# A change to a kernel

A Trainium2 kernel in Tile for eight cores. Each change is traced through the code before it is run; then its result is given, and at the end why.

## The inputs

From the reference program:

~~~python
D_MODEL = 1024
BATCH = 1
SEQ = 256
DEPTH = 1
MOBA_HEADS = 8
MOBA_HEAD_DIM = 64
MOBA_BLOCK = 256
MOBA_TOPK = 3
MOBA_Q_CHUNK = 64
DIFF_HEADS = 4
DIFF_HEAD_DIM = 64
ATTN_Q_BLOCK = 128
ROPE_THETA = 10000.0
N_GROUPS = 4
EXPERTS_PER_GROUP = 8
N_EXPERTS = N_GROUPS * EXPERTS_PER_GROUP
EXPERT_TOPK = 2
D_EXPERT = 512
NORM_EPS = 1e-6
NEG_INF = -1e30
MOBA_WIDTH = MOBA_HEADS * MOBA_HEAD_DIM
DIFF_QK_WIDTH = DIFF_HEADS * 2 * DIFF_HEAD_DIM
DIFF_V_WIDTH = DIFF_HEADS * 2 * DIFF_HEAD_DIM
_SEGMENTS = (MOBA_WIDTH, MOBA_WIDTH, MOBA_WIDTH, DIFF_QK_WIDTH, DIFF_QK_WIDTH, DIFF_V_WIDTH, D_MODEL, D_MODEL)
IN_WIDTH = sum(_SEGMENTS)
IN_SPLITS = tuple(int(s) for s in np.cumsum(_SEGMENTS)[:-1])
kernel_name = 'hybrid_moba_diffattn_hmoe_adaln'
_drawn_inputs = setup_float32
def setup_float32(seed: int = 0) -> dict:
    key = jax.random.key(0)
    ks = jax.random.split(key, 24)
    D = D_MODEL
    def nrm(k, shape, scale):
        return jax.random.normal(k, shape, jnp.float32) * scale
    return {
        'x': nrm(ks[0], (BATCH, SEQ, D), 1.0),
        'c': nrm(ks[1], (BATCH, D), 1.0),
        'w_ada': nrm(ks[2], (DEPTH, D, 6 * D), 0.5 * D ** -0.5),
        'b_ada': nrm(ks[3], (DEPTH, 6 * D), 0.02),
        'norm1_g': 1.0 + nrm(ks[4], (DEPTH, D), 0.02),
        'w_in': nrm(ks[5], (DEPTH, D, IN_WIDTH), D ** -0.5),
        'lambda_q1': nrm(ks[6], (DEPTH, DIFF_HEAD_DIM), 0.1),
        'lambda_k1': nrm(ks[7], (DEPTH, DIFF_HEAD_DIM), 0.1),
        'lambda_q2': nrm(ks[8], (DEPTH, DIFF_HEAD_DIM), 0.1),
        'lambda_k2': nrm(ks[9], (DEPTH, DIFF_HEAD_DIM), 0.1),
        'diff_subln_g': 1.0 + nrm(ks[10], (DEPTH, 2 * DIFF_HEAD_DIM), 0.02),
        'w_proj_moba': nrm(ks[11], (DEPTH, MOBA_WIDTH, D), MOBA_WIDTH ** -0.5),
        'w_proj_diff': nrm(ks[12], (DEPTH, DIFF_V_WIDTH, D), DIFF_V_WIDTH ** -0.5),
        'w_out': nrm(ks[13], (DEPTH, D, D), D ** -0.5),
        'norm2_g': 1.0 + nrm(ks[14], (DEPTH, D), 0.02),
        'w_group': nrm(ks[15], (DEPTH, D, N_GROUPS), D ** -0.5),
        'b_group': nrm(ks[16], (DEPTH, N_GROUPS), 0.01),
        'w_expert': nrm(ks[17], (DEPTH, D, N_EXPERTS), D ** -0.5),
        'b_expert': nrm(ks[18], (DEPTH, N_EXPERTS), 0.01),
        'w_gate': nrm(ks[19], (DEPTH, N_EXPERTS, D, D_EXPERT), D ** -0.5),
        'w_up': nrm(ks[20], (DEPTH, N_EXPERTS, D, D_EXPERT), D ** -0.5),
        'w_down': nrm(ks[21], (DEPTH, N_EXPERTS, D_EXPERT, D), D_EXPERT ** -0.5),
        'final_g': 1.0 + nrm(ks[22], (D,), 0.02),
    }
def setup_float32(seed=0):
    import zlib
    import numpy as np
    out = dict(_drawn_inputs(seed))
    spreads = {}
    factors = {'b_ada': 2.98,
     'norm1_g': 7.835,
     'lambda_q1': 64.0,
     'lambda_k1': 5.392,
     'lambda_q2': 4.232,
     'lambda_k2': 8.0,
     'diff_subln_g': 8.0,
     'norm2_g': 5.443,
     'b_group': 8.0,
     'b_expert': 8.0,
     'final_g': 8.065}
    for name, (base, spread) in spreads.items():
        noise = np.random.default_rng([zlib.crc32(name.encode()), seed]).standard_normal(out[name].shape)
        drawn = base * np.exp(spread * noise) if base else spread * noise
        out[name] = jnp.asarray(drawn.astype(out[name].dtype))
    for name, factor in factors.items():
        out[name] = (out[name] * factor).astype(out[name].dtype)
    return out
def setup_inputs():
    return {k: jnp.asarray(v).astype(jnp.bfloat16) for k, v in setup_float32(0).items()}
~~~

## The kernel

This version passes the check below. Parts that the changes do not touch are left out, as marked.

~~~python
import numpy as np
from concourse import mybir, bass
from concourse.masks import make_identity, make_causal_mask, make_upper_triangular
AX = ("core_a", "core_b", "hbm")
GROUPS = [list(range(8))]
f32 = mybir.dt.float32
f16 = mybir.dt.float16
bf = mybir.dt.bfloat16
ALU = mybir.AluOpType
ACTF = mybir.ActivationFunctionType
XAX = mybir.AxisListType.X
def input_shard_spec():
    return {
        "w_ada": (None, AX, None),
        "c": (None, AX),
        "w_gate": (None, AX, None, None),
        "w_up": (None, AX, None, None),
        "w_down": (None, AX, None, None),
    }
def bc(ap, axis, n):
    a = ap.unsqueeze(axis)
    shape = list(a.shape)
    shape[axis] = n
    return a.broadcast_to(shape)
def rope_consts():
    inv = 1.0 / (10000.0 ** (np.arange(0, 64, 2, dtype=np.float32) / 64))
    ang = np.arange(256, dtype=np.float32)[None, :] * inv[:, None].astype(np.float32)
    cos, sin = np.cos(ang), np.sin(ang)
    return np.stack([cos, sin], 1).astype(np.float32)
def kernel(tc, ins, outs):
    nc = tc.nc
    V, A, G, PE, SP = nc.vector, nc.scalar, nc.gpsimd, nc.tensor, nc.sync
    out = outs[0]
    def mm(o, l, r, s, e):
        return nc.tensor.matmul(o, l, r, start=s, stop=e)
    def exchange(pairs, **kw):
        with tc.collective(replica_groups=GROUPS, shared_outs=[d[:] for d, _ in pairs], sems=len(pairs)) as cc:
            incs = [cc.remote_dma_broadcast_einops(d[:], s[:], remote_sem=cc.sems[i], **kw) for i, (d, s) in enumerate(pairs)]
            for i, (d, s) in enumerate(pairs):
                cc.wait_inc(cc.sems[i], incs[i], acquire=[d[:]])
    with tc.sbuf_pool(name="sbo", bufs=1) as sbo, tc.sbuf_pool(name="sb", bufs=1) as sb, tc.psum_pool(name="ps", bufs=1) as ps:
        _n = [0]
        KB = 1024
        CAP, TOP = 64, 256
        place = {
            "wp": 0, "xg": 0, "ysp0": 4 * KB,  "ysp4": 6 * KB, "ysp6": 7 * KB, "yrp0": 8 * KB, "yrp4": 10 * KB, "yrp6": 11 * KB, "hid": 12 * KB, "fs": 14 * KB,
            "wo": 16 * KB, "ye0": 16 * KB, "ye1": 18 * KB, "sg": 20 * KB, "fo": 24 * KB, "Sg": 28 * KB, "Sw": 29 * KB, "SwT": 30 * KB,
            "hh": 32 * KB, "hl": 36 * KB, "mg": 32 * KB, "x2": 34 * KB, "h2": 35 * KB, "h2h": 36 * KB, "hs0": 37 * KB, "hs1": 38 * KB,
            "ada": 40 * KB, "weu3": 40 * KB, "H0": 48 * KB, "H1": 50 * KB,
            "xs": 53 * KB, "hf": 53 * KB, "weg3": 53 * KB,
            "wi": 61 * KB, "wed3": 61 * KB,
        }
        def T(shape, dt, name):
            _n[0] += 1
            if name in place:
                return sbo.tile(shape, dt, name=f"{name}_{_n[0]}", tag=f"{name}_{_n[0]}", offset=place[name])
            return sb.tile(shape, dt, name=f"{name}_{_n[0]}", tag=f"{name}_{_n[0]}")
        def P(tag, shape, dt=f32):
            _n[0] += 1
            return ps.tile(shape, dt, name=f"p{tag}_{_n[0]}", tag=tag)
        def after(x, *ys):
            for y in ys:
                tc.add_manual_dep(x.ins, y.ins.name, mybir.DependencyInfo(mybir.DependencyClass.NoSync, mybir.DependencyReason.DATA), reason="order")
# ... lines 64 to 66 left out
        V.memset(eps[:], 1e-6)
        def rsqrt(o, i, scale):
            A.activation(o, i, ACTF.Ln, scale=scale, bias=eps[:])
            A.activation(o, o, ACTF.Exp, scale=-0.5)
        chain = []
        def load(o, i, back=None):
            d = SP.dma_start(out=o, in_=i)
            if back:
                if len(chain) >= back:
                    tc.add_manual_dep(d.ins, chain[-back].ins.name, mybir.DependencyInfo(mybir.DependencyClass.Sync, mybir.DependencyReason.DATA), reason="pace")
                chain.append(d)
            return d
        win = ins["w_in"]
        crow = T([1, 128], bf, "crow")
        load(crow[:], ins["c"][:, :])
        ada = T([128, 6144], bf, "ada")
        load(ada[:, 0:2048], ins["w_ada"][0, :, 0:2048])
        xt = T([128, 2, 1024], bf, "xt")
        load(xt[:], ins["x"][0].rearrange("(a p) d -> p a d", p=128))
        vra = T([24, 128], bf, "vra")
        load(vra[0:16, :], ins["b_ada"][0, 0:2048].rearrange("(r p) -> r p", p=128))
        load(vra[16:24, :], ins["norm1_g"][0].rearrange("(r p) -> r p", p=128))
        ropes = T([32, 2, 256], f32, "ropes")
        load(ropes[:], nc.inline_tensor(rope_consts(), name="rope_tab")[:, :, :])
        wi = T([128, 8, 7, 64], bf, "wi")
        for j0, j1 in ((0, 4), (4, 8)):
            rows = win[0, 128 * j0:128 * j1, :].rearrange("(k p) c -> p k c", p=128)
            for i, sg_ in enumerate((0, 3, 1, 4, 2)):
                load(wi[:, j0:j1, i, :], rows[:, :, bass.ds(pid * 64 + 512 * sg_, 64)])
            load(wi[:, j0:j1, 5:7, :].rearrange("p k a c -> p k (a c)"), rows[:, :, bass.ds((pid // 2) * 128 + 2560, 128)])
        load(ada[:, 2048:4096], ins["w_ada"][0, :, 2048:4096], 3)
        vrb = T([57, 128], bf, "vrb")
        load(vrb[0:32, :], ins["b_ada"][0, 2048:6144].rearrange("(r p) -> r p", p=128))
        load(ada[:, 4096:6144], ins["w_ada"][0, :, 4096:6144], 3)
        load(vrb[32:40, :], ins["norm2_g"][0].rearrange("(r p) -> r p", p=128))
        load(vrb[40:41, :], ins["diff_subln_g"][:, :])
        wgt = T([128, 8, 256], bf, "wgt")
        load(wgt[:], win[0, :, bass.ds(pid * 256 + 3072, 256)].rearrange("(k p) c -> p k c", p=128), 3)
        lams = T([1, 4, 64], bf, "lams")
        xo = T([32, 1024], bf, "xo")
        rb = T([1, 36], bf, "rb")
        wrb = T([128, 8, 36], bf, "wrb")
        fgb = T([128, 2, 128], bf, "fgb")
        small = [(lams[:, i, :], ins[n][:, :]) for i, n in enumerate(("lambda_q1", "lambda_k1", "lambda_q2", "lambda_k2"))]
        small += [(xo[:], ins["x"][0, bass.ds(pid * 32, 32), :]), (rb[:, 0:4], ins["b_group"][:, :]), (rb[:, 4:36], ins["b_expert"][:, :])]
        small += [(wrb[:, :, 0:4], ins["w_group"][0].rearrange("(k p) c -> p k c", p=128)), (wrb[:, :, 4:36], ins["w_expert"][0].rearrange("(k p) c -> p k c", p=128))]
        small += [(fgb[32 * c:32 * c + 32], ins["final_g"][:].rearrange("(h c f) -> c h f", h=2, c=4)[c].partition_broadcast(32)) for c in range(4)]
        wp = T([128, 8, 1024], bf, "wp")
        wo = T([128, 8, 1024], bf, "wo")
        for h in range(16):
            n = ("w_proj_moba", "w_proj_diff", "w_out", "w_out")[h // 4]
            load((wp if h < 8 else wo)[:, h % 8, :], ins[n][0, 128 * (h % (8 if h >= 8 else 4)):128 * (h % (8 if h >= 8 else 4)) + 128], 4)
            if h < len(small):
                load(*small[h])
        weg, weu, wed = [], [], []
        def load_gu(e):
            weg.append(T([128, 8, 512], bf, f"weg{e}"))
            weu.append(T([128, 8, 512], bf, f"weu{e}"))
            for w, n in ((weg, "w_gate"), (weu, "w_up")):
                for h in range(4):
                    load(w[e][:, 2 * h:2 * h + 2, :], ins[n][0, e, 256 * h:256 * h + 256].rearrange("(k p) c -> p k c", p=128), 4)
        def load_down(e0):
            for e in (e0, e0 + 1):
                wed.append(T([128, 4, 1024], bf, f"wed{e}"))
            for h in range(2):
                for k in range(2):
                    for e in (e0, e0 + 1):
                        if e0 and h:
                            c = slice(512 + 256 * k, 768 + 256 * k)
                            load(wed[e][:, :, c], ins["w_down"][0, e, :, c].rearrange("(k p) c -> p k c", p=128), 4)
                        else:
                            load(wed[e][:, 2 * k:2 * k + 2, 512 * h:512 * h + 512], ins["w_down"][0, e, 256 * k:256 * k + 256, 512 * h:512 * h + 512].rearrange("(k p) c -> p k c", p=128), 4)
        load_gu(0)
        load_gu(1)
        load_down(0)
        load_gu(2)
        ident = T([128, 128], f32, "ident")
        make_identity(nc, ident[:])
        identb = T([128, 128], bf, "identb")
        G.tensor_copy(identb[:], ident[:])
        ones = T([128, 128], f32, "ones")
        G.memset(ones[:], 1.0)
        onesb = T([128, 1], bf, "onesb")
        G.memset(onesb[:], 1.0)
        cmask = T([128, 384], bf, "cmask")
        G.memset(cmask[:], 0.0)
        make_causal_mask(nc, cmask[:, 0:128], mask_val=-1e30)
        G.tensor_copy(cmask[:, 256:384], cmask[:, 0:128])
        identh = T([128, 128], f16, "identh")
        G.tensor_copy(identh[:], ident[:])
        ustr = T([128, 128], bf, "ustr")
        make_upper_triangular(nc, ustr[:], val=1.0, diag=False)
        uinc = T([128, 128], bf, "uinc")
        make_upper_triangular(nc, uinc[:], val=1.0, diag=True)
        iota_i = T([128, 64], mybir.dt.int32, "iota_i")
        G.iota(iota_i[:], pattern=[[1, 64]], base=1, channel_multiplier=0)
        iota = T([128, 64], f32, "iota")
        G.tensor_copy(iota[:], iota_i[:])
        qsum = T([128, 4, 32], f32, "qsum")
        V.tensor_reduce(qsum[:, 0, :], ident[:].rearrange("p (i t) -> p t i", i=4), XAX, ALU.add)
        for i in range(1, 4):
            G.tensor_copy(qsum[:, i, :], qsum[:, 0, :])
        perm = T([128, 128], f32, "perm")
        G.tensor_copy(perm[:].rearrange("p (h a c) -> p h a c", h=2, a=2)[:, :, 0, :], ident[:].rearrange("p (h a c) -> p h a c", h=2, a=2)[:, :, 1, :])
        G.tensor_copy(perm[:].rearrange("p (h a c) -> p h a c", h=2, a=2)[:, :, 1, :], ident[:].rearrange("p (h a c) -> p h a c", h=2, a=2)[:, :, 0, :])
        zerob = T([128, 512], bf, "zerob")
        G.memset(zerob[:], 0.0)
        rope = T([128, 2, 256], f32, "rope")
        for g in range(4):
            if g % 2:
                G.tensor_copy(rope[32 * g:32 * g + 32], ropes[:])
            else:
                G.tensor_copy(rope[32 * g:32 * g + 32, 0, :], ropes[:, 0, :])
                G.tensor_scalar(rope[32 * g:32 * g + 32, 1, :], ropes[:, 1, :], -1.0, None, ALU.mult)
        pcc = P("a", [128, 1], bf)
        nc.tensor.transpose(pcc[:], crow[:], identb[0:1, 0:1])
        cc_ = T([128, 1], f32, "cc_")
        V.tensor_copy(cc_[:], pcc[:])
        cc_ = cc_[:]
        ce = T([128, 1], f32, "ce")
        cexp = A.activation(ce[:], cc_, ACTF.Exp, scale=-1.0)
        V.tensor_scalar(ce[:], ce[:], 1.0, None, ALU.add)
        V.reciprocal(ce[:], ce[:])
        V.tensor_tensor(ce[:], ce[:], cc_, ALU.mult)
        chl = T([128, 2], f16, "chl")
        V.tensor_copy(chl[:, 0:1], ce[:])
        chl_done = V.tensor_tensor(chl[:, 1:2], ce[:], chl[:, 0:1], ALU.subtract)
        pwm = P("d", [128, 512])
        def warm(n, *prev):
            w = None
            for i in range(n):
                w2 = mm(pwm[:, 0:128], identb[:], identb[:], True, True)
                if w is None and prev:
                    after(w2, *prev)
                w = w2
            return w
        w1 = warm(14)
        def mods_part(c0, n, tag):
            pm = P(tag, [128, n, 2])
            for j in range(n):
                last = mm(pm[:, j, :], ada[:, 128 * (c0 + j):128 * (c0 + j) + 128], chl[:], True, True)
            s = T([128, n], f32, "mods")
            red = V.tensor_reduce(s[:], pm[:], XAX, ALU.add)
            g = T([128, 8, n], f32, "modg")
            exchange([(g, s)], repeat="R P F -> S P R F")
            return g, last, red
        def mods_sum(g, n, bias):
            m = T([128, n], f32, "modm")
            V.tensor_reduce(m[:], g[:].rearrange("p r c -> p c r"), XAX, ALU.add)
            V.tensor_tensor(m[:], m[:], bias, ALU.add)
            return m
        mg1, ml1, mr1 = mods_part(0, 16, "b")
        w2 = warm(40, ml1)
        pva = P("c", [128, 24], bf)
        after(nc.tensor.transpose(pva[:], vra[:], identb[0:24, 0:24]), w2)
        vca = T([128, 24], f32, "vca")
        vcopy = V.tensor_copy(vca[:], pva[:])
        ssq = T([128, 2], f32, "ssq")
        xs = T([128, 2, 1024], f32, "xs")
        xsT = [P(t, [128, 2, 256]) for t in "efgh"]
        after(A.activation(xs[:, 0, :], xt[:, 0, :], ACTF.Square, accum_out=ssq[:, 0:1]), cexp)
        after(V.scalar_tensor_tensor(xs[:, 1, :], xt[:, 1, :], 1.0, xt[:, 1, :], ALU.mult, ALU.mult, accum_out=ssq[:, 1:2]), mr1)
        r1 = T([128, 2], f32, "r1")
        rsqrt(r1[:], ssq[:], 1.0 / 1024)
        A.activation(xs[:, 0, :], xt[:, 0, :], ACTF.Copy, scale=r1[:, 0:1])
        after(vcopy, V.tensor_scalar(xs[:, 1, :], xt[:, 1, :], r1[:, 1:2], None, ALU.mult))
        for j in range(8):
            for a in range(2):
                nc.tensor.transpose(xsT[j // 2][:, j % 2, 128 * a:128 * a + 128], xs[:, a, 128 * j:128 * j + 128], ident[:])
        m1 = mods_sum(mg1, 16, vca[:, 0:16])
        sh1 = m1[:, 0:8]
        A1 = T([128, 8], f32, "A1")
        V.scalar_tensor_tensor(A1[:], m1[:, 8:16], 1.0, vca[:, 16:24], ALU.add, ALU.mult)
        hh = T([128, 8, 256], f16, "hh")
        hl = T([128, 8, 256], f16, "hl")
        hf = T([128, 8, 256], f32, "hf")
        QA, KA, V0, V1 = P("a", [128, 256]), P("b", [128, 256]), P("c", [128, 192]), P("d", [128, 192])
        for j in range(8):
            src = xsT[j // 2][:, j % 2, :]
            A.activation(hf[:, j, :], src, ACTF.Identity, bias=sh1[:, j:j + 1], scale=A1[:, j:j + 1])
            V.tensor_copy(hh[:, j, :], hf[:, j, :])
            (G if j % 3 == 2 else V).tensor_tensor(hl[:, j, :], hf[:, j, :], hh[:, j, :], ALU.subtract)
            for i, hx in enumerate((hh, hl)):
                s, e = (j == 0 and i == 0), (j == 7 and i == 1)
                mm(QA[:], wi[:, j, 0:2, :].rearrange("p a c -> p (a c)"), hx[:, j, :], s, e)
                mm(KA[:], wi[:, j, 2:4, :].rearrange("p a c -> p (a c)"), hx[:, j, :], s, e)
                wv = wi[:, j, 4:7, :].rearrange("p a c -> p (a c)")
                mm(V0[:], hx[:, j, 0:128], wv, s, e)
                qkv = mm(V1[:], hx[:, j, 128:256], wv, s, e)
        pg = [P("e", [128, 256]), None]
        def gates(j, ks, prev):
            for k in ks:
                for i, hx in enumerate((hh, hl)):
                    last = mm(pg[j][:], wgt[:, k, 128 * j:128 * j + 128], hx[:, k, :], k == 0 and i == 0, k == 7 and i == 1)
                    if k == ks[0] and i == 0:
                        after(last, prev)
            return last
        Q, K, Qs, Ks, tq, tk = [T([128, 256], f32, n) for n in ("Q", "K", "Qs", "Ks", "tq", "tk")]
        prot = P("g", [128, 2, 256])
        A.copy(Qs[:], QA[:])
        A.copy(Ks[:], KA[:])
        mm(prot[:, 0, :], perm[:], Qs[:], True, True)
        lastrot = mm(prot[:, 1, :], perm[:], Ks[:], True, True)
        V.tensor_tensor(Q[:], QA[:], rope[:, 0, :], ALU.mult)
        V.tensor_tensor(K[:], KA[:], rope[:, 0, :], ALU.mult)
        V.tensor_tensor(tq[:], prot[:, 0, :], rope[:, 1, :], ALU.mult)
        V.tensor_tensor(tk[:], prot[:, 1, :], rope[:, 1, :], ALU.mult)
        V.tensor_tensor(Q[:], Q[:], tq[:], ALU.add)
        V.tensor_tensor(K[:], K[:], tk[:], ALU.add)
        gates(0, range(8), lastrot)
        vs = [T([128, 256], f32, "vs") for _ in range(2)]
        for a, v in ((0, V0), (1, V1)):
            A.copy(vs[a][:, 0:64], v[:, 0:64])
            A.copy(vs[a][:, 64:256], v[:, 0:192])
        oT = []
        S_ = [P("a", [128, 384]), P("b", [128, 384])]
        for h in range(2):
            mm(S_[h][:], identb[:], cmask[:], True, False)
        for h in range(2):
            b0 = 64 * h
            S = S_[h]
            mm(S[:, 0:128], Q[b0:b0 + 64, 0:128], K[b0:b0 + 64, 0:128], False, False)
            smm = mm(S[:, 128:384], Q[b0:b0 + 64, 128:256], K[b0:b0 + 64, :], False, True)
        pvb = P("c", [128, 41], bf)
        after(nc.tensor.transpose(pvb[:], vrb[0:41, :], identb[0:41, 0:41]), smm)
        vcb = T([128, 41], f32, "vcb")
        V.tensor_copy(vcb[:], pvb[:])
        mg2, ml2, _ = mods_part(16, 32, "d")
        pg[1] = P("f", [128, 256])
        gates(1, range(5), ml2)
        PT_ = [P("c", [128, 384]), P("d", [128, 384])]
        for h in range(2):
            S = S_[h]
            mx = T([128, 2], f32, "mx")
            V.tensor_reduce(mx[:, 0:1], S[:, 0:128], XAX, ALU.max)
            V.tensor_reduce(mx[:, 1:2], S[:, 128:384], XAX, ALU.max)
            V.tensor_scalar(mx[:], mx[:], -0.125, None, ALU.mult)
            pr = T([128, 384], f32, "pr")
            sm = T([128, 2], f32, "sm")
            A.activation(pr[:, 0:128], S[:, 0:128], ACTF.Exp, bias=mx[:, 0:1], scale=0.125, accum_out=sm[:, 0:1])
            A.activation(pr[:, 128:384], S[:, 128:384], ACTF.Exp, bias=mx[:, 1:2], scale=0.125, accum_out=sm[:, 1:2])
            V.reciprocal(sm[:], sm[:])
            dg = T([128, 2, 128], f32, "dg")
            for a in range(2):
                dgl = V.tensor_scalar(dg[:, a, :], ident[:], sm[:, a:a + 1], None, ALU.mult)
            PT = PT_[h]
            for i in range(3):
                mm(PT[:, 128 * i:128 * i + 128], pr[:, 128 * i:128 * i + 128], dg[:, min(i, 1), :], True, True)
            pt = T([128, 384], f32, "pt")
            ptl = (A.copy if h else V.tensor_copy)(pt[:], PT[:])
            O = P("ab"[h], [128, 256])
            vsl = slice(128 * h, 128 * h + 128)
            mm(O[:, 0:128], vs[0][:, vsl], pt[:, 0:128], True, True)
            mm(O[:, 128:256], vs[0][:, vsl], pt[:, 128:256], True, False)
            oml = mm(O[:, 128:256], vs[1][:, vsl], pt[:, 256:384], False, True)
            o = T([128, 8, 32], f32, "o")
            ocp = A.copy(o[:], O[:].rearrange("p (s t) -> p s t", s=8))
            oT.append(o)
        load_gu(3)
        load_down(2)
        gates(1, range(5, 8), oml)
        m2 = mods_sum(mg2, 32, vcb[:, 0:32])
        g1, sh2, sc2, g2 = [m2[:, 8 * i:8 * i + 8] for i in range(4)]
        A2 = T([128, 8], f32, "A2")
        V.scalar_tensor_tensor(A2[:], sc2, 1.0, vcb[:, 32:40], ALU.add, ALU.mult)
        wr = T([128, 8, 36], f32, "wr")
        G.tensor_copy(wr[:], wrb[:])
        rb32 = T([1, 36], f32, "rb32")
        G.tensor_copy(rb32[:], rb[:])
        sh2b = T([128, 8, 32], f32, "sh2b")
        V.tensor_copy(sh2b[:], bc(sh2, 2, 32))
        pbias = P("e", [32, 36])
        mm(pbias[:], ones[0:1, 0:32], rb32[:], True, False)
        for j in range(8):
            mm(pbias[:], sh2b[:, j, :], wr[:, j, :], False, j == 7)
        biasr = T([32, 36], f32, "biasr")
        V.tensor_copy(biasr[:], pbias[:])
        gs = T([128, 8, 2, 32], f32, "gs")
        for j in range(2):
            A.activation(gs[:, :, j, :], pg[j][:].rearrange("p (s t) -> p s t", s=8), ACTF.Exp, scale=-1.0)
            V.tensor_scalar(gs[:, :, j, :], gs[:, :, j, :], 1e18, 1.0, ALU.min, ALU.add)
            A.activation(gs[:, :, j, :], gs[:, :, j, :], ACTF.Ln)
            A.activation(gs[:, :, j, :], gs[:, :, j, :], ACTF.Exp, scale=-1.0)
# ... lines 350 to 359 left out
        lp = T([1, 2, 64], f32, "lp")
        after(V.tensor_tensor(lp[:], lams[:, 0::2, :], lams[:, 1::2, :], ALU.mult), ptl)
        l2 = T([1, 2], f32, "l2")
        V.tensor_reduce(l2[:], lp[:], XAX, ALU.add)
        A.activation(l2[:], l2[:], ACTF.Exp)
        nlam = T([1, 1], f32, "nlam")
        V.tensor_tensor(nlam[:], l2[:, 1:2], l2[:, 0:1], ALU.subtract)
        V.tensor_scalar(nlam[:], nlam[:], -0.2, None, ALU.add)
        pl = P("c", [128, 1])
        mm(pl[:], ones[0:1, :], nlam[:], True, True)
# ... lines 370 to 419 left out
        for kh in range(2):
            for zh in range(2):
                for c in range(4):
                    cb = 4 * zh + c
                    for k in range(4 * kh, 4 * kh + 4):
                        for i, hx in enumerate((mh, ml)):
                            mm(pz[zh][:, c, :], wo[:, k, 128 * cb:128 * cb + 128], hx[:, k, :], False, kh == 1 and c == 3 and k == 7 and i == 1)
        x2 = T([128, 8, 32], f32, "x2")
        XA = T([128, 8, 32], f32, "XA")
# ... lines 429 to 432 left out
        for zh in range(2):
            c = slice(4 * zh, 4 * zh + 4)
            V.tensor_tensor(x2[:, c], pz[zh][:], bc(g1[:, c], 2, 32), ALU.mult)
            V.tensor_tensor(x2[:, c], x2[:, c], xT[:, c], ALU.add)
            A.activation(s2[:, c], x2[:, c], ACTF.Square)
            V.tensor_tensor(XA[:, c], x2[:, c], bc(A2[:, c], 2, 32), ALU.mult)
            A.copy(XAh[:, c], XA[:, c])
            for j in range(4 * zh, 4 * zh + 4):
                mm(pr_[:], XA[:, j, :], wr[:, j, :], j == 0, j == 7)
            for j in range(4 * zh, 4 * zh + 4):
                lastp2 = mm(p2[:], s2[:, j, :], ones[:, 0:1], j == 0, j == 7)
        r2 = T([32, 1], f32, "r2")
        A.activation(r2[:], p2[:], ACTF.Ln, scale=1.0 / 1024, bias=eps[0:32])
        A.activation(r2[:], r2[:], ACTF.Exp, scale=-0.5)
        pn = P("e", [32, 1024], f16)
        for j in range(8):
            lastpn = nc.tensor.transpose(pn[:, 128 * j:128 * j + 128], XAh[:, j, :], identh[:])
            if j == 0:
                after(lastpn, lastp2)
        px2 = P("f", [128, 2, 128])
        for h in range(2):
            wx = mm(px2[:, h, :], x2[:, 4 * h:4 * h + 4, :].rearrange("p c t -> p (c t)"), ident[:], True, True)
            after(wx, lastpn)
        pwm3 = P("d", [128, 512])
        for i in range(68):
            after(mm(pwm3[:, 0:128], identb[:], identb[:], True, True), wx)
        x2n = T([128, 2, 128], f32, "x2n")
        hs = [T([32, 512], f16, f"hs{i}") for i in range(2)]
        ws = T([32, 32], f16, "ws")
        lg = T([32, 36], f32, "lg")
        V.scalar_tensor_tensor(lg[:], pr_[:], r2[:], biasr[:], ALU.mult, ALU.add)
        ngm = T([32, 1], f32, "ngm")
        V.tensor_reduce(ngm[:], lg[:, 0:4], XAX, ALU.max, negate=True)
        gx = T([32, 4], f32, "gx")
        gsum = T([32, 1], f32, "gsum")
        A.activation(gx[:], lg[:, 0:4], ACTF.Exp, bias=ngm[:], accum_out=gsum[:])
        pen = T([32, 4], f32, "pen")
        V.tensor_scalar(pen[:], lg[:, 0:4], ngm[:], 0.0, ALU.add, ALU.is_lt)
        em = T([32, 32], f32, "em")
        V.scalar_tensor_tensor(em[:].rearrange("t (g e) -> t g e", g=4), bc(pen[:], 2, 8), -1e30, lg[:, 4:36].rearrange("t (g e) -> t g e", g=4), ALU.mult, ALU.add)
        m8 = T([32, 8], f32, "m8")
        V.max(m8[:], em[:])
        nm1 = T([32, 1], f32, "nm1")
        V.tensor_scalar(nm1[:], m8[:, 0:1], -1.0, None, ALU.mult)
        A.activation(hs[0][:], pn[:, 0:512], ACTF.Copy, scale=r2[:])
        ex = T([32, 32], f32, "ex")
        exi = A.activation(ex[:], em[:], ACTF.Exp, bias=nm1[:])
        after(A.activation(hs[1][:], pn[:, 512:1024], ACTF.Copy, scale=r2[:]), exi)
        esum = T([32, 1], f32, "esum")
        V.scalar_tensor_tensor(ex[:], em[:], m8[:, 1:2], ex[:], ALU.is_ge, ALU.mult, accum_out=esum[:])
        V.tensor_tensor(esum[:], esum[:], gsum[:], ALU.mult)
        V.reciprocal(esum[:], esum[:])
        V.tensor_scalar(ws[:], ex[:], esum[:], None, ALU.mult)
        after(A.copy(x2n[:], px2[:]), exi)
        H = [T([128, 2, 512], f16, f"H{i}") for i in range(2)]
        Wa = T([128, 2, 32], f16, "Wa")
        exchange([(H[0], hs[0]), (Wa, ws), (H[1], hs[1])], repeat="R t f -> S (R t) f", strict_dest=False)
        vpid = V.partition_id()
        mk = T([128, 2, 4], bf, "mk")
        wsel = Wa[:, :, bass.ds(vpid * 4, 4)]
        V.tensor_scalar(mk[:], wsel, 0.0, None, ALU.is_gt)
        pc = P("g", [128, 2, 4])
        mm(pc[:, 0, :], ustr[:], mk[:, 0, :], True, False)
        mm(pc[:, 0, :], ustr[:], mk[:, 1, :], False, True)
        mm(pc[:, 1, :], uinc[:], mk[:, 0, :], True, False)
        mm(pc[:, 1, :], ustr[:], mk[:, 1, :], False, True)
        ps1 = T([128, 2, 4], f32, "ps1")
        V.scalar_tensor_tensor(ps1[:], pc[:], 1.0, mk[:], ALU.add, ALU.mult)
        Sg = T([128, 2, 4, 64], f16, "Sg")
        for a in range(2):
            sgl = V.tensor_tensor(Sg[:, a], bc(iota[:], 1, 4), bc(ps1[:, a, :], 2, 64), ALU.is_equal)
        Wm = T([128, 2, 4], f32, "Wm")
        after(V.tensor_copy(Wm[:], wsel), sgl)
        xg = T([128, 8, 256], bf, "xg")
        def gather():
            for q in range(4):
                px = P("cdab"[q], [128, 2, 256])
                for j in range(2):
                    for a in range(2):
                        mm(px[:, j, :], H[q // 2][:, a, 128 * (2 * (q % 2) + j):128 * (2 * (q % 2) + j) + 128], Sg[:, a].rearrange("p e c -> p (e c)"), a == 0, a == 1)
                for j in range(2):
                    b = 2 * q + j
                    if q % 2:
                        A.activation(xg[:, b, :], px[:, j, :], ACTF.Identity, bias=sh2[:, b:b + 1])
                    else:
                        V.tensor_scalar(xg[:, b, :], px[:, j, :], sh2[:, b:b + 1], None, ALU.add)
        def spread(dst):
            for pr2 in range(2):
                pw = P("cd"[pr2], [128, 2, 128], bf)
                for a in range(2):
                    nc.tensor.transpose(pw[:, a, :], Sw[:, a, 2 * pr2:2 * pr2 + 2, :].rearrange("p e c -> p (e c)"), identb[:])
                A.copy(dst[:, pr2, :].rearrange("q (p a) -> q a p", a=2), pw[:])
        gather()
        Sw = T([128, 2, 4, 64], bf, "Sw")
        G.tensor_tensor(Sw[:], Sg[:], bc(Wm[:], 3, 64), ALU.mult)
        SwT = T([128, 2, 256], bf, "SwT")
# ... lines 529 to 531 left out
        sg = T([128, 4, 4, 64], f32, "sg")
# ... lines 533 to 536 left out
        for z in range(4):
            mm(yT[z][:].rearrange("p j t -> p (j t)"), zerob[:, 0:128], zerob[:], True, False)
        def gate_up(e, hid, main=True):
            pgu = P("ab"[e % 2], [128, 2, 4, 64])
            for w, i in ((weg, 0), (weu, 1)):
# ... lines 542 to 552 left out
            return last, silu, hm
        def down(pr2, c0, c1, tag, hid, prev=None):
            py = P(tag, [128, c1 - c0])
            e = 2 * pr2
            for k in range(4):
                for q in range(2):
                    last = nc.tensor.matmul(py[64 * q:64 * q + 64, :], hid[:, e + q, k, :], wed[e + q][:, k, c0:c1], start=k == 0, stop=k == 3, tile_position=(0, 64 * q))
                    if prev is not None and k == 0:
                        after(last, prev)
            (V.tensor_copy if tag == "c" else A.copy)(ye[pr2][:, c0:c1], py[:])
            return last
        def combine(pr2, b0, b1, prev, SwT, main=True):
            for j in range(b0, b1):
                last = mm(yT[j // 2][:, j % 2, :], ye[pr2][:, 128 * j:128 * j + 128], SwT[:, pr2, :], False, main and pr2 == 1 and j % 2 == 1)
                if j == b0:
                    after(last, prev)
            return last
        gate_up(0, hid)
        gl, _, _ = gate_up(1, hid)
        dl = down(0, 0, 512, "c", hid, gl)
        down(0, 512, 1024, "d", hid, dl)
        g2l, _, _ = gate_up(2, hid)
        combine(0, 0, 8, g2l, SwT)
        gl, silu, h3 = gate_up(3, hid)
# ... lines 577 to 595 left out
        fo = [T([128, 2, 256], bf, f"fo{i}") for i in range(4)]
        def tail(lastc, keep=False):
            for p, (b0, b1) in enumerate(parts):
                for j in range(b0, b1):
# ... lines 600 to 627 left out
            with tc.collective(replica_groups=GROUPS, shared_outs=[f[:] for f in fo], sems=4) as cz:
# ... lines 629 to 633 left out
                for i in range(4):
                    cz.wait_inc(cz.sems[i], tot[i], acquire=[fo[i][:]])
            for i in range(4):
                (A if i % 2 else SP).dma_start(out=out[0].rearrange("(p a) d -> p a d", a=2)[:, :, 256 * i:256 * i + 256], in_=fo[i][:])
# ... lines 638 to 662 left out
~~~

## The check

Each version is built for the chip and then run in the instruction-level simulator with its race detector on. The run must end, and the outputs must be finite and agree with the reference within bounds. A version can fail by a data race, a semaphore race, a deadlock, NaN or inf, wrong values, a read of memory that it has not written, or a refusal by the build. The simulator fills memory that was never written with NaN and refuses most reads of bytes that still belong to an earlier tile. Tile gives a tile its slot at its first write; tiles of one tag take their slots in the order in which the code first writes them, while other ready work may be reordered; a deadlock over slots is found when the kernel is built. The race detector takes semaphore waits and drains, with what follows from them, as order. Queue order serves between TensorE's matmuls and transposes, except in the row-tile case below; on another engine it does not order a compute instruction's write after an earlier compute instruction's read, whatever the distance. It also counts as data races, when nothing orders them, two engines on one PSUM bank and 32-partition quadrant, reads included; two matmuls from different row tiles of one tiling mode into one bank and quadrant; and two Pool instructions in which different Q7 cores both read or both write the same 16 partitions, the cores being counted from each operand's start partition. A wait on an engine's compute instruction covers its earlier compute instructions. Most reads of SBUF or PSUM bytes last written under another tensor's name are refused, padding included.

## Change 1, to the kernel above

~~~diff
--- before.py
+++ after.py
@@ -13,6 +13,8 @@
     return {
         "w_ada": (None, AX, None),
         "c": (None, AX),
+        "w_group": (None, AX, None),
+        "w_expert": (None, AX, None),
         "w_gate": (None, AX, None, None),
         "w_up": (None, AX, None, None),
         "w_down": (None, AX, None, None),
@@ -44,10 +46,10 @@
         CAP, TOP = 64, 256
         place = {
             "wp": 0, "xg": 0, "ysp0": 4 * KB,  "ysp4": 6 * KB, "ysp6": 7 * KB, "yrp0": 8 * KB, "yrp4": 10 * KB, "yrp6": 11 * KB, "hid": 12 * KB, "fs": 14 * KB,
-            "wo": 16 * KB, "ye0": 16 * KB, "ye1": 18 * KB, "sg": 20 * KB, "fo": 24 * KB, "Sg": 28 * KB, "Sw": 29 * KB, "SwT": 30 * KB,
+            "wo": 16 * KB, "ye0": 16 * KB, "ye1": 18 * KB, "sg": 20 * KB, "fo": 24 * KB, "Sg": 28 * KB, "Sw": 29 * KB, "SwT": 30 * KB, "fgb": 31 * KB,
             "hh": 32 * KB, "hl": 36 * KB, "mg": 32 * KB, "x2": 34 * KB, "h2": 35 * KB, "h2h": 36 * KB, "hs0": 37 * KB, "hs1": 38 * KB,
             "ada": 40 * KB, "weu3": 40 * KB, "H0": 48 * KB, "H1": 50 * KB,
-            "xs": 53 * KB, "hf": 53 * KB, "weg3": 53 * KB,
+            "xs": 53 * KB, "hf": 16 * KB, "weg3": 53 * KB,
             "wi": 61 * KB, "wed3": 61 * KB,
         }
         def T(shape, dt, name):
@@ -105,12 +107,12 @@
         lams = T([1, 4, 64], bf, "lams")
         xo = T([32, 1024], bf, "xo")
         rb = T([1, 36], bf, "rb")
-        wrb = T([128, 8, 36], bf, "wrb")
-        fgb = T([128, 2, 128], bf, "fgb")
-        small = [(lams[:, i, :], ins[n][:, :]) for i, n in enumerate(("lambda_q1", "lambda_k1", "lambda_q2", "lambda_k2"))]
+        wrl = T([128, 36], bf, "wrl")
+        fgr = T([8, 128], bf, "fgr")
+        small = [(wrl[:, 0:4], ins["w_group"][0]), (wrl[:, 4:36], ins["w_expert"][0])]
+        small += [(lams[:, i, :], ins[n][:, :]) for i, n in enumerate(("lambda_q1", "lambda_k1", "lambda_q2", "lambda_k2"))]
         small += [(xo[:], ins["x"][0, bass.ds(pid * 32, 32), :]), (rb[:, 0:4], ins["b_group"][:, :]), (rb[:, 4:36], ins["b_expert"][:, :])]
-        small += [(wrb[:, :, 0:4], ins["w_group"][0].rearrange("(k p) c -> p k c", p=128)), (wrb[:, :, 4:36], ins["w_expert"][0].rearrange("(k p) c -> p k c", p=128))]
-        small += [(fgb[32 * c:32 * c + 32], ins["final_g"][:].rearrange("(h c f) -> c h f", h=2, c=4)[c].partition_broadcast(32)) for c in range(4)]
+        small += [(fgr[:], ins["final_g"][:].rearrange("(r p) -> r p", p=128))]
         wp = T([128, 8, 1024], bf, "wp")
         wo = T([128, 8, 1024], bf, "wo")
         for h in range(16):
@@ -169,6 +171,9 @@
         perm = T([128, 128], f32, "perm")
         G.tensor_copy(perm[:].rearrange("p (h a c) -> p h a c", h=2, a=2)[:, :, 0, :], ident[:].rearrange("p (h a c) -> p h a c", h=2, a=2)[:, :, 1, :])
         G.tensor_copy(perm[:].rearrange("p (h a c) -> p h a c", h=2, a=2)[:, :, 1, :], ident[:].rearrange("p (h a c) -> p h a c", h=2, a=2)[:, :, 0, :])
+        fsel = T([8, 2, 4, 32], bf, "fsel")
+        for h in range(2):
+            G.tensor_copy(fsel[:, h], bc(identb[0:8, 4 * h:4 * h + 4], 2, 32))
         zerob = T([128, 512], bf, "zerob")
         G.memset(zerob[:], 0.0)
         rope = T([128, 2, 256], f32, "rope")
@@ -201,39 +206,48 @@
                 w = w2
             return w
         w1 = warm(14)
-        def mods_part(c0, n, tag):
+        def mods_part(c0, n, tag, extra=()):
             pm = P(tag, [128, n, 2])
             for j in range(n):
                 last = mm(pm[:, j, :], ada[:, 128 * (c0 + j):128 * (c0 + j) + 128], chl[:], True, True)
             s = T([128, n], f32, "mods")
             red = V.tensor_reduce(s[:], pm[:], XAX, ALU.add)
             g = T([128, 8, n], f32, "modg")
-            exchange([(g, s)], repeat="R P F -> S P R F")
+            exchange([(g, s), *extra], repeat="R P F -> S P R F")
             return g, last, red
-        def mods_sum(g, n, bias):
+        def mods_sum(g, n, bias, prev=None):
             m = T([128, n], f32, "modm")
-            V.tensor_reduce(m[:], g[:].rearrange("p r c -> p c r"), XAX, ALU.add)
+            mred = V.tensor_reduce(m[:], g[:].rearrange("p r c -> p c r"), XAX, ALU.add)
+            if prev is not None:
+                after(mred, prev)
             V.tensor_tensor(m[:], m[:], bias, ALU.add)
             return m
         mg1, ml1, mr1 = mods_part(0, 16, "b")
-        w2 = warm(40, ml1)
+        w2 = warm(11, ml1)
         pva = P("c", [128, 24], bf)
-        after(nc.tensor.transpose(pva[:], vra[:], identb[0:24, 0:24]), w2)
+        pvt = nc.tensor.transpose(pva[:], vra[:], identb[0:24, 0:24])
+        after(pvt, w2)
+        w2 = warm(27, pvt)
         vca = T([128, 24], f32, "vca")
         vcopy = V.tensor_copy(vca[:], pva[:])
         ssq = T([128, 2], f32, "ssq")
         xs = T([128, 2, 1024], f32, "xs")
         xsT = [P(t, [128, 2, 256]) for t in "efgh"]
         after(A.activation(xs[:, 0, :], xt[:, 0, :], ACTF.Square, accum_out=ssq[:, 0:1]), cexp)
-        after(V.scalar_tensor_tensor(xs[:, 1, :], xt[:, 1, :], 1.0, xt[:, 1, :], ALU.mult, ALU.mult, accum_out=ssq[:, 1:2]), mr1)
+        xsq = V.scalar_tensor_tensor(xs[:, 1, :], xt[:, 1, :], 1.0, xt[:, 1, :], ALU.mult, ALU.mult, accum_out=ssq[:, 1:2])
+        after(xsq, mr1)
+        after(vcopy, xsq)
         r1 = T([128, 2], f32, "r1")
         rsqrt(r1[:], ssq[:], 1.0 / 1024)
         A.activation(xs[:, 0, :], xt[:, 0, :], ACTF.Copy, scale=r1[:, 0:1])
-        after(vcopy, V.tensor_scalar(xs[:, 1, :], xt[:, 1, :], r1[:, 1:2], None, ALU.mult))
+        xsc = V.tensor_scalar(xs[:, 1, :], xt[:, 1, :], r1[:, 1:2], None, ALU.mult)
+        after(xsc, vcopy)
         for j in range(8):
             for a in range(2):
-                nc.tensor.transpose(xsT[j // 2][:, j % 2, 128 * a:128 * a + 128], xs[:, a, 128 * j:128 * j + 128], ident[:])
-        m1 = mods_sum(mg1, 16, vca[:, 0:16])
+                xtr = nc.tensor.transpose(xsT[j // 2][:, j % 2, 128 * a:128 * a + 128], xs[:, a, 128 * j:128 * j + 128], ident[:])
+                if j == 0:
+                    after(xtr, w2)
+        m1 = mods_sum(mg1, 16, vca[:, 0:16], xsc)
         sh1 = m1[:, 0:8]
         A1 = T([128, 8], f32, "A1")
         V.scalar_tensor_tensor(A1[:], m1[:, 8:16], 1.0, vca[:, 16:24], ALU.add, ALU.mult)
@@ -245,14 +259,21 @@
             src = xsT[j // 2][:, j % 2, :]
             A.activation(hf[:, j, :], src, ACTF.Identity, bias=sh1[:, j:j + 1], scale=A1[:, j:j + 1])
             V.tensor_copy(hh[:, j, :], hf[:, j, :])
-            (G if j % 3 == 2 else V).tensor_tensor(hl[:, j, :], hf[:, j, :], hh[:, j, :], ALU.subtract)
+            (G if j in (1, 3, 5) else V).tensor_tensor(hl[:, j, :], hf[:, j, :], hh[:, j, :], ALU.subtract)
             for i, hx in enumerate((hh, hl)):
                 s, e = (j == 0 and i == 0), (j == 7 and i == 1)
                 mm(QA[:], wi[:, j, 0:2, :].rearrange("p a c -> p (a c)"), hx[:, j, :], s, e)
-                mm(KA[:], wi[:, j, 2:4, :].rearrange("p a c -> p (a c)"), hx[:, j, :], s, e)
+                qk = mm(KA[:], wi[:, j, 2:4, :].rearrange("p a c -> p (a c)"), hx[:, j, :], s, e)
+        def values(js, prev):
+            for j in js:
                 wv = wi[:, j, 4:7, :].rearrange("p a c -> p (a c)")
-                mm(V0[:], hx[:, j, 0:128], wv, s, e)
-                qkv = mm(V1[:], hx[:, j, 128:256], wv, s, e)
+                for i, hx in enumerate((hh, hl)):
+                    s, e = (j == 0 and i == 0), (j == 7 and i == 1)
+                    first = mm(V0[:], hx[:, j, 0:128], wv, s, e)
+                    if j == js[0] and i == 0:
+                        after(first, prev)
+                    last = mm(V1[:], hx[:, j, 128:256], wv, s, e)
+            return last
         pg = [P("e", [128, 256]), None]
         def gates(j, ks, prev):
             for k in ks:
@@ -265,7 +286,8 @@
         prot = P("g", [128, 2, 256])
         A.copy(Qs[:], QA[:])
         A.copy(Ks[:], KA[:])
-        mm(prot[:, 0, :], perm[:], Qs[:], True, True)
+        vl = values(range(0, 2), qk)
+        after(mm(prot[:, 0, :], perm[:], Qs[:], True, True), vl)
         lastrot = mm(prot[:, 1, :], perm[:], Ks[:], True, True)
         V.tensor_tensor(Q[:], QA[:], rope[:, 0, :], ALU.mult)
         V.tensor_tensor(K[:], KA[:], rope[:, 0, :], ALU.mult)
@@ -273,27 +295,30 @@
         V.tensor_tensor(tk[:], prot[:, 1, :], rope[:, 1, :], ALU.mult)
         V.tensor_tensor(Q[:], Q[:], tq[:], ALU.add)
         V.tensor_tensor(K[:], K[:], tk[:], ALU.add)
-        gates(0, range(8), lastrot)
-        vs = [T([128, 256], f32, "vs") for _ in range(2)]
-        for a, v in ((0, V0), (1, V1)):
-            A.copy(vs[a][:, 0:64], v[:, 0:64])
-            A.copy(vs[a][:, 64:256], v[:, 0:192])
+        vl = values(range(2, 6), lastrot)
         oT = []
         S_ = [P("a", [128, 384]), P("b", [128, 384])]
         for h in range(2):
-            mm(S_[h][:], identb[:], cmask[:], True, False)
+            after(mm(S_[h][:], identb[:], cmask[:], True, False), vl)
         for h in range(2):
             b0 = 64 * h
             S = S_[h]
             mm(S[:, 0:128], Q[b0:b0 + 64, 0:128], K[b0:b0 + 64, 0:128], False, False)
             smm = mm(S[:, 128:384], Q[b0:b0 + 64, 128:256], K[b0:b0 + 64, :], False, True)
-        pvb = P("c", [128, 41], bf)
-        after(nc.tensor.transpose(pvb[:], vrb[0:41, :], identb[0:41, 0:41]), smm)
+        vl = values(range(6, 8), smm)
+        vs = [T([128, 256], f32, "vs") for _ in range(2)]
+        for a, v in ((0, V0), (1, V1)):
+            cp = (A.copy, V.tensor_copy)[a]
+            cp(vs[a][:, 0:64], v[:, 0:64])
+            cp(vs[a][:, 64:256], v[:, 0:192])
+        pvb = P("h", [128, 41], bf)
+        after(nc.tensor.transpose(pvb[:], vrb[0:41, :], identb[0:41, 0:41]), vl)
         vcb = T([128, 41], f32, "vcb")
         V.tensor_copy(vcb[:], pvb[:])
-        mg2, ml2, _ = mods_part(16, 32, "d")
+        wrg = T([128, 8, 36], bf, "wrg")
+        mg2, ml2, _ = mods_part(16, 32, "g", [(wrg, wrl)])
         pg[1] = P("f", [128, 256])
-        gates(1, range(5), ml2)
+        gates(0, range(4), ml2)
         PT_ = [P("c", [128, 384]), P("d", [128, 384])]
         for h in range(2):
             S = S_[h]
@@ -324,13 +349,14 @@
             oT.append(o)
         load_gu(3)
         load_down(2)
-        gates(1, range(5, 8), oml)
+        gl = gates(0, range(4, 8), oml)
+        gates(1, range(8), gl)
         m2 = mods_sum(mg2, 32, vcb[:, 0:32])
         g1, sh2, sc2, g2 = [m2[:, 8 * i:8 * i + 8] for i in range(4)]
         A2 = T([128, 8], f32, "A2")
         V.scalar_tensor_tensor(A2[:], sc2, 1.0, vcb[:, 32:40], ALU.add, ALU.mult)
         wr = T([128, 8, 36], f32, "wr")
-        G.tensor_copy(wr[:], wrb[:])
+        G.tensor_copy(wr[:], wrg[:])
         rb32 = T([1, 36], f32, "rb32")
         G.tensor_copy(rb32[:], rb[:])
         sh2b = T([128, 8, 32], f32, "sh2b")
@@ -457,6 +483,10 @@
         for i in range(68):
             after(mm(pwm3[:, 0:128], identb[:], identb[:], True, True), wx)
         x2n = T([128, 2, 128], f32, "x2n")
+        pfg = P("h", [128, 2, 128])
+        for h in range(2):
+            after(mm(pfg[:, h, :], fsel[:, h].rearrange("r c t -> r (c t)"), fgr[:], True, True), wx)
+        fgb = T([128, 2, 128], f32, "fgb")
         hs = [T([32, 512], f16, f"hs{i}") for i in range(2)]
         ws = T([32, 32], f16, "ws")
         lg = T([32, 36], f32, "lg")
@@ -482,7 +512,8 @@
         V.scalar_tensor_tensor(ex[:], em[:], m8[:, 1:2], ex[:], ALU.is_ge, ALU.mult, accum_out=esum[:])
         V.tensor_tensor(esum[:], esum[:], gsum[:], ALU.mult)
         V.reciprocal(esum[:], esum[:])
-        V.tensor_scalar(ws[:], ex[:], esum[:], None, ALU.mult)
+        wsl = V.tensor_scalar(ws[:], ex[:], esum[:], None, ALU.mult)
+        after(V.tensor_copy(fgb[:], pfg[:]), wsl)
         after(A.copy(x2n[:], px2[:]), exi)
         H = [T([128, 2, 512], f16, f"H{i}") for i in range(2)]
         Wa = T([128, 2, 32], f16, "Wa")
~~~

### Trace

1. The hunks in order.
 - Shard spec: `w_group` and `w_expert` split on axis 1 over eight cores.
 - `place`: `fgb` gets 31 KB; `hf` moves from 53 KB to 16 KB.
 - Loads: `wrl` [128,36], `fgr` [8,128], new order in `small`.
 - `fsel` [8,2,4,32] on Pool.
 - `mods_part` gains `extra`; `mods_sum` gains `prev`; warm-up split 11 + 27; Vector order edges turned.
 - Pool takes j = 1, 3, 5 of `hl`; `values` splits the V0/V1 matmuls.
 - `gates(0)` later; `pvb` to tag h; second `pm` to tag g, with the `wrg` exchange.
 - `wr` from `wrg`; `pfg` in tag h; `fgb` in f32, copied after `wsl`.

2. Sharding. 1024 rows over 8 cores leave [128,4] and [128,32], so `ins["w_group"][0]` fits `wrl[:, 0:4]` and `ins["w_expert"][0]` fits `wrl[:, 4:36]`. All 36 columns are written. The exchange `"R P F -> S P R F"` puts rank r's row p at `wrg[p, r, :]`, which is row 128r+p. The old `(k p) c -> p k c` gave row 128k+p in `[p, k]`. The rank order matches the order by which `vpid * 4` selects the local experts. The values agree.

3. Semaphores in the second exchange. There are two pairs, hence `sems=len(pairs)` = 2; pair 0 uses `cc.sems[0]`, pair 1 `cc.sems[1]`, each with its own `wait_inc` and `acquire`. No wait can be met by the other pair's increment. `G.tensor_copy(wr[:], wrg[:])` follows the acquire. `wrl` is loaded at h = 0 and 1, ahead of the exchange in code, and Tile tracks that read after write. A row of 72 bytes is not a multiple of 64; the Trainium skill states only dtype alignment for operands, and each row begins at a multiple of 2.

4. Is `small` fully consumed? Its length is 2+4+3+1 = 10, below the 16 trips. At h = 9 `fgr` loads. Nothing is dropped.

5. `final_g`. Old: partition 32c+t, half h holds row 4h+c of the 8×128 view. New: `fsel[r,h,c,t] = identb[r,4h+c]`, and the matmul gives `pfg[32c+t,h,f] = fgr[4h+c,f]`. For h = 1, c = 3 it picks row 7, as before. K = 8 for both operands, both bf16, starting at partition 0. Two start/stop matmuls share bank h; the second clears bits, not data, as the Trainium skill's PSUM page says, and neither group continues, so the first half stays. Both Pool copies into `fsel` use partitions 0–7, core 0 only. The copy into `fgb` is a Vector PSUM read, which is legal. The f32 readers lie in `tail`, partly left out.

6. `fgb` at 31 KB takes 2·128·4 = 1 KB, 31–32 KB. `SwT` ends at 31 KB, `hh` starts at 32 KB. The overlap is with `wo` (16–32 KB), whose last reads are the `pz` matmuls. The copy has an edge after `wsl`, which depends on the router, which depends on `x2` and so on `pz`. `wo` can be released first, with no cycle.

7. `hf` at 16 KB takes 8·256·4 = 8 KB, 16–24 KB, inside `wo`. Can the two cohabit? `wo` is written in code before `hf` and read at `pz` after it. If `wo` takes its slot first, `hf` waits for `wo`'s release, that waits for `pz`, and `pz` needs attention, which needs `hh` from `hf`: a deadlock. If `hf` goes first, the `wo` load waits only for the Vector and Pool reads of `hf`.

8. Which first write comes first? The tags differ, so code order does not fix it; readiness does. Ahead of `wo`'s first load on the chain stand about 0.5 MB each for `ada` thirds, `x` and `wgt`, 0.9 MB of `wi` in short runs, and 2 MB of `wp` paced four deep: about 5.4 MB. At the skill's roughly 360 GB/s that is about 15 µs before overhead, and the 128-byte runs of `wi` fall under the 512-byte line-rate minimum. `hf` needs the first 0.5 MB of `ada`, 16 small matmuls, one small exchange and the transposes. The warm-up between `ml1` and the transposes, 11 + 27 matmuls at about 107 ns cold, is sized for some 4 µs. That places `hf` near 11–12 µs. `hf` then very probably goes first and is nearly through its eight trips when `wo` becomes ready.

9. With `hf` first, does a held SP queue close a cycle? `hf` needs `m1`, `xsT` and nothing loaded after `wo`. The loads behind `wo[0]` are `rb`'s tail, `fgr` and expert weights, none an input of `hf`. `wrl` and `lams` sit before it. No cycle; the order itself is an estimate, not a proof.

10. Order edges early on. PE: `ml1` → 11 warm → `pvt` → 27 warm → first `xtr`. Vector: `mr1` → `xsq` → `vcopy` → `xsc` → `mred`. `vcopy` needs `pvt`; `xsc` needs `r1` from both `ssq` columns, the second from `xsq`. The old edge of `vcopy` after `xsc` is gone, so there is no loop.

11. `values`: ranges 0–1, 2–5, 6–7. Start falls at j = 0, i = 0, stop at j = 7, i = 1, each in its own bank (c, d). Matmuls in between go to g, a and b, so no start flag clears the open groups. S_[0] and S_[1] take a and b after the reads of QA and KA, none of which needs `values` beyond what precedes it. `vs[0]` and `vs[1]` are copied by Scalar and Vector from c and d, different banks.

12. Tags. `pvb` in h follows `xsT[3]`, read by the `hf` activations. `pm` in g follows `prot`, whose readers `tq` and `tk` need no later matmul. `PT_` in c and d follow the `vs` copies. `pbias` in e waits for the Scalar read of `pg[0]` in `gs`; that read needs `gates(0)` to k = 7, issued before by the edges through `gl`, and not `pbias`. `pfg` in h waits for whichever earlier h tile; the users in 370–419 are left out, and its own reader, the copy into `fgb`, has an edge after `wsl`.

13. `gates(0, range(4))` starts at k = 0 and `gates(0, range(4, 8))` stops at k = 7; `gates(1, range(8))` holds both flags. `hh` and `hl` are still held by those reads, so `mg` at 32 KB waits for those of `hh`; these gates need nothing from `mg`.

14. Pool for j = 1, 3, 5: all SBUF, full partitions, an operation Pool already ran. `hl` has the same bytes and readers.

15. Weighing: the values and semaphores agree, and the new PSUM tags close without a cycle. The riskiest access is the first write of `hf` over the range of `wo`. It is closed by the chain `load((wp if h < 8 else wo)...` paced behind 2 MB of `wp`, which lets `hf` take the space first. The leftover risk is a build deadlock if that order flips. The forecast is a pass.

Verdict before the run: it passes the check (chance of passing: 73 in 100).

### Result

The version deadlocked.

~~~text
concourse.bass_interp.DeadlockException: Deadlock detected!
Tile hf_61_397 (needed by I-402, InstActivation from kernel.py::260) is waiting for a slot of tag 'hf_61' (without tag= or offset=, a tile's tag is its name) of pool 'sbo' (bufs=1); live tiles on the bytes of that tag's free slots: wo_16_146.
Tile weu3_102_627 (needed by I-632, InstDMACopy from kernel.py::75) is waiting for a slot of tag 'weu3_102' (without tag= or offset=, a tile's tag is its name) of pool 'sbo' (bufs=1); live tiles on the bytes of that tag's free slots: ada_3_110.
If tiles on the same bytes must be live at the same time, give one of them other bytes, for example with offset= or a larger ring window.
Core 0, ins I-403, InstTensorCopy from kernel.py::261 deadlocked waiting for instruction I-402, InstActivation from kernel.py::260 to complete in instruction I-403
Core 0, ins I-404, InstTensorTensor from kernel.py::262 deadlocked waiting for instruction I-402, InstActivation from kernel.py::260 to complete in instruction I-404
Core 0, ins I-404, InstTensorTensor from kernel.py::262 deadlocked waiting for instruction I-403, InstTensorCopy from kernel.py::261 to complete in instruction I-404
Core 0, ins I-405, InstMatmult from kernel.py::37 deadlocked waiting for instruction I-403, InstTensorCopy from kernel.py::261 to complete in instruction I-405
Core 0, ins I-406, InstMatmult from kernel.py::37 deadlocked waiting for instruction I-403, InstTensorCopy from kernel.py::261 to complete in instruction I-406
Core 0, ins I-407, InstMatmult from kernel.py::37 deadlocked waiting for instruction I-404, InstTensorTensor from kernel.py::262 to complete in instruction I-407
Core 0, ins I-407, InstMatmult from kernel.py::37 deadlocked waiting for instruction I-405, InstMatmult from kernel.py::37 to start in instruction I-407
Core 0, ins I-408, InstMatmult from kernel.py::37 deadlocked waiting for instruction I-404, InstTensorTensor from kernel.py::262 to complete in instruction I-408
[cut]
~~~

## Trying a fix

Step 7 found it: hf_61, first written by I-402 at line 260, waits for wo_16_146, because tiles placed by offset that overlap keep the code order of first writes. The weu3/ada_3 wait follows from it. `hf` needs bytes whose earlier users finish without it, as those of `xs` at 53 KB do.

~~~diff
--- before.py
+++ after.py
@@ -50,5 +50,5 @@
             "hh": 32 * KB, "hl": 36 * KB, "mg": 32 * KB, "x2": 34 * KB, "h2": 35 * KB, "h2h": 36 * KB, "hs0": 37 * KB, "hs1": 38 * KB,
             "ada": 40 * KB, "weu3": 40 * KB, "H0": 48 * KB, "H1": 50 * KB,
-            "xs": 53 * KB, "hf": 16 * KB, "weg3": 53 * KB,
+            "xs": 53 * KB, "hf": 53 * KB, "weg3": 53 * KB,
             "wi": 61 * KB, "wed3": 61 * KB,
         }
~~~

At 53 KB `hf` waits only for the last transposes of `xs`, which write `xsT` in tags e to h and need nothing from `hf`. `hf` ends at 61 KB, where `wi` starts, and `weg3` follows it as before the change. `fgb` at 31 KB also follows `wo`, but nothing before `pz` needs it. The left-out tag users and the moved gates and values may hide a second fault, yet none shows in the printed lines. Chance of passing: 80 in 100.

The patched version passed the check.

The run confirms that returning `hf` to 53 KB clears both slot waits and that no second fault stops the check; the patched version was not run on a chip. The patch cures the fault. It gives up one part of the change, an `hf` apart from `xs`: the first `hf` activation again waits for the last transposes of `xs`. The rest of the change stays.

## Why change 1 failed

Of tiles placed by offset that overlap, Tile keeps the first writes in program order, each waiting for the last use of the tiles written earlier on its bytes. This is settled from the tools' source. The loads of `wo` stand before the `hf` loop, so `wo` keeps its bytes until the `pz` matmuls, which themselves need `hf`. Part of that path, the making of `mh` and `ml`, stands in left-out lines; the message itself names `wo_16_146` as the live tile on the bytes of `hf_61`. Before the change, `"hf": 53 * KB` put it on the bytes of `xs`, whose uses all finish without `hf`.

On a chip. The build stops while the instructions are being ordered, so no program exists and nothing reaches a chip.

The trace in hindsight. Step 7 found the cycle and both outcomes. Step 8 then decided wrongly: "The tags differ, so code order does not fix it; readiness does" and "`hf` then very probably goes first". For overlapping tiles placed by offset, code order does fix it, whatever the tags. The estimate of 15 µs of DMA traffic against 11–12 µs of compute therefore had no bearing, since an earlier readiness of `hf` could not have put it ahead of `wo`.

Step 9 examined only the favourable order, and step 15 said that the access "is closed by" the paced chain of loads; its edges order loads among loads and say nothing of `hf`.

The patched version leaves the loads where they were and changes only the offset of `hf`.

To carry over. When tiles placed by `offset=` overlap, check whether any use of the tile written first in the code depends on the tile written later. If one does, the build deadlocks, whichever would be ready first. A time estimate settles nothing here: give one tile other bytes, or change the code order of the first writes if that order closes no cycle of its own.
